# A change to a kernel

A Trainium2 kernel in Tile. Each change is traced through the code before it is run; then its result is given, and at the end why.

## The inputs

From the reference program:

~~~python
D_MODEL = 2048
BATCH = 1
SEQ = 256
DEPTH = 2
N_HEADS = 16
HEAD_DIM = D_MODEL // N_HEADS
D_FF = 4 * D_MODEL
N_META = 16
BLOCK = 128
N_A_LAYERS = DEPTH // 2
N_B_LAYERS = DEPTH - N_A_LAYERS
RMS_EPS = 1e-6
FGATE_BIAS_LO = 1.0
FGATE_BIAS_HI = 6.0
kernel_name = "yoco_fox_stickbreak_hybrid"
_drawn_inputs = setup_inputs
def setup_inputs(seed: int = 0) -> dict:
    key = jax.random.key(seed)
    ks = jax.random.split(key, 16)
    f32 = jnp.float32
    d_in_scale = D_MODEL ** -0.5
    x = jax.random.normal(ks[0], (BATCH, SEQ, D_MODEL), f32)
    meta_tokens = jax.random.normal(ks[1], (N_META, D_MODEL), f32)
    norm_attn = 1.0 + 0.02 * jax.random.normal(ks[2], (DEPTH, D_MODEL), f32)
    norm_mlp = 1.0 + 0.02 * jax.random.normal(ks[3], (DEPTH, D_MODEL), f32)
    w_up = jax.random.normal(ks[4], (DEPTH, D_MODEL, D_FF), f32) * d_in_scale
    w_down = jax.random.normal(ks[5], (DEPTH, D_FF, D_MODEL), f32) * (D_FF ** -0.5)
    fox_w_in = jax.random.normal(ks[6], (N_A_LAYERS, D_MODEL, 3 * D_MODEL + N_HEADS), f32) * d_in_scale
    fox_b_f = (jnp.linspace(FGATE_BIAS_LO, FGATE_BIAS_HI, N_HEADS, dtype=f32)[None, :]
               + 0.1 * jax.random.normal(ks[7], (N_A_LAYERS, N_HEADS), f32))
    fox_w_o = jax.random.normal(ks[8], (N_A_LAYERS, D_MODEL, D_MODEL), f32) * d_in_scale
    kv_norm = 1.0 + 0.02 * jax.random.normal(ks[9], (D_MODEL,), f32)
    w_kv = jax.random.normal(ks[10], (D_MODEL, 2 * D_MODEL), f32) * d_in_scale
    sb_w_q = jax.random.normal(ks[11], (N_B_LAYERS, D_MODEL, D_MODEL), f32) * d_in_scale
    sb_w_o = jax.random.normal(ks[12], (N_B_LAYERS, D_MODEL, D_MODEL), f32) * d_in_scale
    final_norm = 1.0 + 0.02 * jax.random.normal(ks[13], (D_MODEL,), f32)
    return {"x": x, "meta_tokens": meta_tokens, "norm_attn": norm_attn, "norm_mlp": norm_mlp,
            "w_up": w_up, "w_down": w_down, "fox_w_in": fox_w_in, "fox_b_f": fox_b_f,
            "fox_w_o": fox_w_o, "kv_norm": kv_norm, "w_kv": w_kv, "sb_w_q": sb_w_q,
            "sb_w_o": sb_w_o, "final_norm": final_norm}
def setup_inputs(seed=0):
    import zlib
    import numpy as np
    out = dict(_drawn_inputs(seed))
    spreads = {}
    factors = {'norm_attn': 4.969, 'kv_norm': 6.2, 'final_norm': 7.708, 'norm_mlp': 3.262}
    for name, (base, spread) in spreads.items():
        noise = np.random.default_rng([zlib.crc32(name.encode()), seed]).standard_normal(out[name].shape)
        drawn = base * np.exp(spread * noise) if base else spread * noise
        out[name] = __import__('jax').numpy.asarray(drawn.astype(out[name].dtype))
    for name, factor in factors.items():
        out[name] = (out[name] * factor).astype(out[name].dtype)
    return out
~~~

## The kernel

This version passes the check below.

~~~python
import math
from contextlib import ExitStack
import concourse.bass as bass
import concourse.tile as tile
from concourse import mybir
from concourse._compat import with_exitstack
from concourse.masks import make_identity
F32 = mybir.dt.float32
F32R = mybir.dt.float32r
AF = mybir.ActivationFunctionType
ALU = mybir.AluOpType
AX = mybir.AxisListType
P = 128
D = 2048
NC = D // P
M = 16
S = 256
T = M + S
EPS = 1e-6
BIG = 1.0e30
QSCALE = 1.0 / math.sqrt(P)
N_FF = 4
ROWS = {0: (48, 368), M: (0, 320)}
XROW = 640
G_A0, G_M0, G_KV, G_A1, G_M1, G_FIN = range(6)
@with_exitstack
def yoco_kernel(ctx: ExitStack, tc: tile.TileContext, hT_in, gains, b_f, w_f, w_qkv0, w_o0, w_up, w_dn,
                w_kv, w_q1, w_o1, outT):
    nc = tc.nc
    const = ctx.enter_context(tc.tile_pool(name="const", bufs=1))
    wraw = ctx.enter_context(tc.tile_pool(name="wraw", bufs=4))
    align = ctx.enter_context(tc.tile_pool(name="align", bufs=1))
    wspl = ctx.enter_context(tc.tile_pool(name="wspl", bufs=4))
    xs = ctx.enter_context(tc.tile_pool(name="xs", bufs=2))
    tmp = ctx.enter_context(tc.tile_pool(name="tmp", bufs=2))
    att = ctx.enter_context(tc.tile_pool(name="att", bufs=2))
    pacc = ctx.enter_context(tc.tile_pool(name="pacc", bufs=4, space=bass.MemoryType.PSUM))
    patt = ctx.enter_context(tc.tile_pool(name="patt", bufs=4, space=bass.MemoryType.PSUM))
    nc.scalar.preload_act_table_set("natural_log_exp_and_others")
    hT = const.tile([P, NC, T], F32, name="hT")
    g_sb = const.tile([P, 6, NC], F32, name="g_sb")
    bf_sb = const.tile([NC, 1], F32, name="bf_sb")
    mean_w = const.tile([P, P], F32, name="mean_w")
    nc.vector.memset(mean_w, 1.0 / D)
    idle = patt.tile([P, 512], F32, tag="patt", name="idle")
    for _ in range(9):
        nc.tensor.matmul(idle[:, :P], mean_w, mean_w, start=True, stop=True)
    ident = const.tile([P, P], F32, name="ident")
    make_identity(nc, ident)
    nones = const.tile([P, P], F32, name="nones")
    nc.vector.memset(nones, -1.0)
    nones_r = const.tile([P, P], F32R, name="nones_r")
    nc.vector.tensor_copy(nones_r, nones)
    ntri = const.tile([P, P], F32, name="ntri")
    nc.gpsimd.memset(ntri, -1.0)
    nc.gpsimd.affine_select(out=ntri, in_=ntri, compare_op=ALU.is_ge, fill=0.0, base=0,
                            pattern=[[-1, P]], channel_multiplier=1)
    ntri_r = const.tile([P, P], F32R, name="ntri_r")
    nc.vector.tensor_copy(ntri_r, ntri)
    maskA = const.tile([P, 416], F32, name="maskA")
    nc.gpsimd.memset(maskA, 0.0)
    nc.gpsimd.affine_select(out=maskA[:, 0:144], in_=maskA[:, 0:144], compare_op=ALU.is_ge, fill=BIG,
                            base=M, pattern=[[-1, 144]], channel_multiplier=1)
    nc.gpsimd.affine_select(out=maskA[:, 144:416], in_=maskA[:, 144:416], compare_op=ALU.is_ge, fill=BIG,
                            base=M + P, pattern=[[-1, T]], channel_multiplier=1)
    maskM = const.tile([P, 4, 32], F32, name="maskM")
    nc.gpsimd.memset(maskM, 0.0)
    nc.gpsimd.affine_select(out=maskM, in_=maskM, compare_op=ALU.is_ge, fill=BIG, base=0,
                            pattern=[[-32, 4], [-1, 32]], channel_multiplier=1)
    nc.gpsimd.affine_select(out=maskM, in_=maskM, compare_op=ALU.is_ge, fill=BIG, base=31,
                            pattern=[[32, 4], [0, 32]], channel_multiplier=-1)
    maskB = const.tile([P, 400], F32, name="maskB")
    nc.gpsimd.memset(maskB, 0.0)
    nc.gpsimd.affine_select(out=maskB[:, 0:256], in_=maskB[:, 0:256], compare_op=ALU.is_gt, fill=-BIG,
                            base=M, pattern=[[1, 256]], channel_multiplier=-1)
    nc.gpsimd.affine_select(out=maskB[:, 256:400], in_=maskB[:, 256:400], compare_op=ALU.is_gt, fill=-BIG,
                            base=0, pattern=[[1, 144]], channel_multiplier=-1)
    maskC = const.tile([P, 4, M], F32, name="maskC")
    nc.gpsimd.memset(maskC, 0.0)
    nc.gpsimd.affine_select(out=maskC, in_=maskC, compare_op=ALU.is_gt, fill=-BIG, base=M,
                            pattern=[[32, 4], [1, M]], channel_multiplier=-1)
    nc.gpsimd.affine_select(out=maskC, in_=maskC, compare_op=ALU.is_ge, fill=-BIG, base=-M,
                            pattern=[[-32, 4], [0, M]], channel_multiplier=1)
    maskD = const.tile([P, 8, M], F32, name="maskD")
    nc.gpsimd.memset(maskD, 1.0)
    nc.gpsimd.affine_select(out=maskD, in_=maskD, compare_op=ALU.is_ge, fill=0.0, base=0,
                            pattern=[[-M, 8], [0, M]], channel_multiplier=1)
    nc.gpsimd.affine_select(out=maskD, in_=maskD, compare_op=ALU.is_ge, fill=0.0, base=M - 1,
                            pattern=[[M, 8], [0, M]], channel_multiplier=-1)
    pad = align.tile([P, 32], F32, name="pad")
    nc.gpsimd.memset(pad, 0.0)
    eps_sb = pad[:, 31:32]
    nc.gpsimd.memset(eps_sb, EPS)
    class Split:
        def __init__(self, label, t0):
            n = T - t0
            self.t0 = t0
            rows = xs.tile([P, NC * XROW + 64], F32R, tag="x", name=f"x_{label}")
            hi, lo = ROWS[t0]
            rows = rows[:, hi:hi + NC * XROW].rearrange("p (c t) -> p c t", c=NC)
            d = lo - hi
            self.hi, self.lo = rows[:, :, :n], rows[:, :, d:d + n]
            if t0:
                self.wide = rows[:, :, :n + 6]
                nc.gpsimd.tensor_copy(rows[:, :, n:n + 6], pad[:, :6].unsqueeze(1).to_broadcast([P, NC, 6]))
    def split_chunk(sp, gi, c):
        g = g_sb[:, gi, c:c + 1]
        nc.scalar.activation(sp.hi[:, c], hT[:, c, sp.t0:], AF.Copy, scale=g)
        nc.vector.scalar_tensor_tensor(out=sp.lo[:, c], in0=hT[:, c, sp.t0:], scalar=g,
                                       in1=sp.hi[:, c].bitcast(F32), op0=ALU.mult, op1=ALU.subtract)
    class Norm:
        def __init__(self, label, t0):
            self.label, self.t0 = label, t0
            self.acc = tmp.tile([P, T], F32, tag="ssq", bufs=1, name=f"ssq_{label}")
        def add(self, c):
            t0 = self.t0
            if c == 0:
                nc.scalar.activation(self.acc[:, t0:], hT[:, c, t0:], AF.Square)
                return
            sq = tmp.tile([P, T], F32, tag="sq", name=f"sq_{self.label}_{c}")
            nc.scalar.activation(sq[:, t0:], hT[:, c, t0:], AF.Square)
            nc.vector.tensor_tensor(out=self.acc[:, t0:], in0=self.acc[:, t0:], in1=sq[:, t0:], op=ALU.add)
        def finish(self):
            n = T - self.t0
            ps = patt.tile([P, 512], F32, tag="patt", name=f"pms_{self.label}")
            nc.tensor.matmul(ps[:, :n], mean_w, self.acc[:, self.t0:], start=True, stop=True)
            a = tmp.tile([P, T], F32, tag="sq", name=f"rs_a_{self.label}")
            y = tmp.tile([P, T], F32, tag="rs_y", bufs=1, name=f"rs_y_{self.label}")
            t = tmp.tile([P, T], F32, tag="sq", name=f"rs_t_{self.label}")
            r = tmp.tile([P, T], F32, tag="rstd", name=f"rstd_{self.label}")
            nc.vector.tensor_scalar(a[:, :n], ps[:, :n], EPS, None, op0=ALU.add)
            nc.scalar.activation(y[:, :n], a[:, :n], AF.Ln)
            nc.scalar.activation(y[:, :n], y[:, :n], AF.Exp, scale=-0.5)
            nc.vector.tensor_tensor(out=t[:, :n], in0=y[:, :n], in1=y[:, :n], op=ALU.mult)
            nc.vector.tensor_tensor(out=t[:, :n], in0=t[:, :n], in1=a[:, :n], op=ALU.mult)
            nc.vector.tensor_scalar(t[:, :n], t[:, :n], -0.5, 1.5, op0=ALU.mult, op1=ALU.add)
            nc.vector.tensor_tensor(out=r[:, self.t0:], in0=y[:, :n], in1=t[:, :n], op=ALU.mult)
            return r
    uid = [0]
    queued, pinned = [], [False]
    def gemm_matmul(*args, **kw):
        ins = nc.tensor.matmul(*args, **kw).ins
        if queued and pinned[0]:
            tc.add_manual_dep(ins, queued[0].name, mybir.DependencyInfo(mybir.DependencyClass.NoSync,
                                                                        mybir.DependencyReason.DATA))
        queued[:] = [ins]
    def gemm_group(wblk, sp, t0, evac, before={}, after={}, load_x=None):
        uid[0] += 1
        u = uid[0]
        accs = [pacc.tile([P, 512], F32, tag="acc", name=f"acc_{u}_{m}") for m in range(4)]
        n = T - t0
        for kb in range(4):
            src_w = wblk[kb].rearrange("p (k c) -> p k c", k=4)
            if kb in before:
                before[kb]()
            piece = 1 if load_x is not None and kb < 2 else 2
            raws = [wraw.tile([P, 2, 512], F32, tag="raw", name=f"raw_{u}_{kb}_{hf}") for hf in range(2)]
            for k0 in range(0, 4, piece):
                if load_x is not None:
                    load_x(range(4 * kb + k0, 4 * kb + k0 + piece))
                if load_x is not None and kb == k0 == 0:
                    for c0 in (0, 256):
                        nc.scalar.dma_start(raws[0][:, 0, c0:c0 + 256], src_w[:, 0, c0:c0 + 256])
                else:
                    nc.sync.dma_start(raws[k0 // 2][:, k0 % 2:k0 % 2 + piece], src_w[:, k0:k0 + piece])
            parts = []
            for hf in range(2):
                whi, wlo = (wspl.tile([P, 2, 576], F32R, tag=f"w{x}", name=f"w{x}_{u}_{kb}_{hf}") for x in ("hi", "lo"))
                o = 16 if t0 else 0
                whi, wlo = whi[:, :, o:o + 512], wlo[:, :, o:o + 512]
                boxes = [(o, piece, 0, 512) for o in range(0, 2, piece)]
                if load_x is not None and kb == hf == 0:
                    boxes[:1] = [(0, 1, 0, 256), (0, 1, 256, 512)]
                for o, no, c0, c1 in boxes:
                    src = raws[hf][:, o:o + no, c0:c1]
                    hp, lp = whi[:, o:o + no, c0:c1], wlo[:, o:o + no, c0:c1]
                    on_act = nc.scalar.activation(hp, src, AF.Copy)
                    on_dve = nc.vector.tensor_tensor(out=lp, in0=src, in1=hp.bitcast(F32), op=ALU.subtract)
                parts.append((whi, wlo))
            if kb in after:
                with tc.issue_after(on_act.ins), tc.issue_after(on_dve.ins):
                    after[kb]()
            if load_x is not None and kb == 0:
                runs = [([kc], range(4)) for kc in range(4)]
            elif kb in (0, 3):
                runs = [(range(4), [m]) for m in range(4)]
            else:
                runs = [(range(2 * hf, 2 * hf + 2), range(4)) for hf in range(2)]
            pinned[0] = load_x is None
            for kcs, ms in runs:
                pairs = ((0, sp.hi), (0, sp.lo), (1, sp.hi))
                if t0:
                    products = [(kc, m, *pair) for pair in pairs for kc in kcs for m in ms]
                else:
                    products = [(kc, m, *pair) for m in ms for kc in kcs for pair in pairs]
                left = {m: 3 * len(kcs) for m in ms}
                wide = [(0, 0, 0), (1, 0, 1), (2, 1, 1)] if t0 and u % 4 == 1 else []
                for kc, m, part, x in products:
                    first, left[m] = kb == kc == 0 and left[m] == 3 * len(kcs), left[m] - 1
                    nw = n
                    if m == 3 and x is sp.hi and (kb, kc, part) in wide:
                        x, nw = sp.wide, n + 6
                    gemm_matmul(accs[m][:, :nw], parts[kc // 2][part][:, kc % 2, m * P:(m + 1) * P], x[:, 4 * kb + kc],
                                start=first, stop=kb == kc == 3 and left[m] == 0)
                if kb == 3:
                    for m in ms:
                        evac(m, accs[m][:, :n])
    def residual_add(c, acc, t0, t1=T):
        nc.vector.tensor_tensor(out=hT[:, c, t0:t1], in0=acc, in1=hT[:, c, t0:t1], op=ALU.add)
    norm = Norm("a0", 0)
    xa = Split("a0", 0)
    box = {}
    def load_x(chunks):
        c0, n = chunks[0], len(chunks)
        nc.sync.dma_start(hT[:, c0:c0 + n, :], hT_in[:, c0:c0 + n, :])
        if c0 == 0:
            nc.sync.dma_start(g_sb, gains)
        for c in chunks:
            split_chunk(xa, G_A0, c)
    def first_norm(kb):
        if kb == 1:
            box["wf"] = load_gates()
        for c in range(4 * kb, 4 * kb + 4):
            norm.add(c)
    fq_sb = const.tile([P, 2, NC], F32, name="fq_sb")
    fqm_sb = const.tile([P, 4], F32, name="fqm_sb")
    f_dram = tc.dram_tile([NC, T], F32, name="f_dram")
    def load_gates():
        nc.scalar.dma_start(bf_sb, b_f)
        wf_sb = att.tile([P, NC, NC], F32, tag="v_sb", name="wf_sb")
        wf = att.tile([P, NC, 2 * NC], F32R, tag="v_sb", name="wf")
        nc.scalar.dma_start(wf_sb, w_f)
        nc.scalar.activation(wf[:, :, :NC], wf_sb, AF.Copy)
        nc.vector.tensor_tensor(out=wf[:, :, NC:], in0=wf_sb, in1=wf[:, :, :NC].bitcast(F32), op=ALU.subtract)
        both = att.tile([P, P], F32, tag="pk", name="both")[:2 * NC, :NC]
        nc.vector.tensor_tensor(out=both, in0=ident[:2 * NC, :NC], in1=ident[:2 * NC, NC:2 * NC], op=ALU.add)
        return wf, both
    def gate_products():
        wf, _ = box["wf"]
        pf = box["pf"] = patt.tile([P, 512], F32, tag="patt", name="pf")
        for k in range(NC):
            nc.tensor.matmul(pf[:2 * NC, :T], wf[:, k, :], xa.hi[:, k], start=k == 0, stop=False)
            nc.tensor.matmul(pf[:2 * NC, :T], wf[:, k, :], xa.lo[:, k], start=False, stop=k == NC - 1)
    def forget_gates(rstd):
        parts = tmp.tile([P, T], F32, tag="relu", name="parts")[:2 * NC]
        nc.vector.tensor_tensor(out=parts, in0=box["pf"][:2 * NC, :T], in1=rstd[:2 * NC, :], op=ALU.mult)
        pf = patt.tile([P, 512], F32, tag="patt", name="pf_sum")
        nc.tensor.matmul(pf[:NC, :T], box["wf"][1], parts, start=True, stop=True)
        fx = tmp.tile([P, T], F32, tag="relu", name="fx")[:NC]
        fe = tmp.tile([P, T], F32, tag="u2", name="fe")[:NC]
        fc = tmp.tile([P, T], F32, tag="relu", name="fc")[:NC]
        nc.vector.tensor_scalar(fx, pf[:NC, :T], bf_sb, None, op0=ALU.add)
        nc.scalar.activation(fe, fx, AF.Abs)
        nc.scalar.activation(fe, fe, AF.Exp, scale=-1.0)
        nc.scalar.activation(fe, fe, AF.Ln, bias=1.0)
        nc.vector.scalar_tensor_tensor(out=fx, in0=fx, scalar=0.0, in1=fe, op0=ALU.min, op1=ALU.subtract)
        nc.vector.memset(fe, 0.0)
        nc.vector.tensor_tensor_scan(out=fc, data0=fx, data1=fe, initial=0.0, op0=ALU.add, op1=ALU.add)
        pf = patt.tile([P, 512], F32, tag="patt", name="pfq")
        for b in range(2):
            nc.tensor.transpose(pf[:, b * NC:(b + 1) * NC], fc[:, M + b * P:M + (b + 1) * P], ident[:NC, :NC])
        nc.vector.tensor_copy(fq_sb, pf[:, :2 * NC].rearrange("p (b h) -> p b h", b=2))
        nc.scalar.dma_start(f_dram, fc)
        for g in range(4):
            nc.scalar.dma_start(fqm_sb[:, g:g + 1], f_dram[4 * g:4 * g + 4, :32].rearrange("h (t o) -> h t o", o=1))
    def split(hl, src):
        nc.scalar.activation(hl[:, 0], src, AF.Copy)
        nc.vector.tensor_tensor(out=hl[:, 1], in0=src, in1=hl[:, 0].bitcast(F32), op=ALU.subtract)
    def token_major(vT, pr, t0, label):
        pv = patt.tile([P, 2, 2, P], F32, tag="patt", name=f"pv_{label}")
        for i in range(2):
            for b in range(2):
                nc.tensor.transpose(pv[:, i, b, :], vT[:, 2 * pr + i, t0 + b * P:t0 + b * P + P], ident)
        v0 = att.tile([P, 2, 2, P], F32R, tag="v_sb", name=f"v0_{label}")
        v1 = tmp.tile([P, T], F32, tag="u2", name=f"v1_{label}")[:, :2 * P].rearrange("p (i d) -> p i d", i=2)
        split(v0, pv[:, :, 0, :])
        nc.scalar.copy(v1, pv[:, :, 1, :])
        return v0, v1
    def by_parts(out, a, b, start, stop=False):
        for k, (i, j) in enumerate(((0, 0), (0, 1), (1, 0))):
            nc.tensor.matmul(out, a[i], b[j], start=start and k == 0, stop=stop and k == 2)
    def weighted(po, v0, p0, i):
        by_parts(po[:, i, :], [v0[:, k, i, :] for k in range(2)], [p0[:, k, i, :] for k in range(2)], i == 0)
    def packed(src, label):
        n = src.shape[2]
        t = att.tile([P, P], F32, tag="pk", name=f"pk_{label}")[:, :4 * n]
        nc.gpsimd.tensor_copy(t.rearrange("p (h t) -> p h t", h=4), src)
        return t
    def corners(a, b, label):
        t = att.tile([P, P], F32, tag="pk", name=f"pk_{label}")
        for i, src in enumerate((a, b)):
            nc.gpsimd.tensor_copy(t.rearrange("p (h c t) -> p h c t", h=4, c=2)[:, :, i, :], src)
        return t
    def put_split(sp, h, nh, t, n, src):
        hi, lo = (x[:, h:h + nh, t - sp.t0:t - sp.t0 + n] for x in (sp.hi, sp.lo))
        nc.scalar.activation(hi, src, AF.Copy)
        nc.vector.tensor_tensor(out=lo, in0=src, in1=hi.bitcast(F32), op=ALU.subtract)
    ao = Split("o0", 0)
    for g in range(4):
        qT = att.tile([P, 4, T], F32, tag="qT", bufs=4, name=f"qT0_{g}")
        kT = att.tile([P, 4, T], F32, tag="kT", bufs=1, name=f"kT0_{g}")
        vT = att.tile([P, 4, T], F32, tag="vT", bufs=1, name=f"vT0_{g}")
        def evac_q(m, acc, qT=qT):
            nc.vector.scalar_tensor_tensor(out=qT[:, m, :], in0=acc, scalar=-QSCALE, in1=box["rstd"],
                                           op0=ALU.mult, op1=ALU.mult)
        def evac_kv(m, acc, t):
            nc.vector.tensor_tensor(out=t[:, m, :], in0=acc, in1=box["rstd"], op=ALU.mult)
        if g == 0:
            gemm_group(w_qkv0[0], xa, 0, lambda m, acc, qT=qT: nc.scalar.copy(qT[:, m, :], acc),
                       after={kb: (lambda kb=kb: first_norm(kb)) for kb in range(4)}, load_x=load_x)
            gate_products()
            box["rstd"] = norm.finish()
            for m in range(4):
                evac_q(m, qT[:, m, :])
            forget_gates(box["rstd"])
        else:
            gemm_group(w_qkv0[3 * g], xa, 0, evac_q)
        fk = att.tile([P, 4, T], F32, tag="qT", bufs=4, name=f"fk_{g}")
        nc.scalar.dma_start(fk, f_dram[4 * g:4 * g + 4, :].unsqueeze(0).to_broadcast([P, 4, T]))
        s = att.tile([P, 4, 416], F32, tag="s", bufs=1, name=f"s_{g}")
        def decays(j):
            for i, (o, n) in enumerate(((0, 144), (144, T))):
                nc.vector.scalar_tensor_tensor(out=s[:, j, o:o + n], in0=fk[:, j, :n],
                                               scalar=fq_sb[:, i, 4 * g + j:4 * g + j + 1],
                                               in1=maskA[:, o:o + n], op0=ALU.subtract, op1=ALU.add)
        gemm_group(w_qkv0[3 * g + 1], xa, 0, lambda m, acc: evac_kv(m, acc, kT),
                   after={j: (lambda j=j: decays(j)) for j in range(4)})
        q2 = att.tile([P, 2, 4, P], F32R, tag="pp", bufs=3, name=f"q2_{g}")
        split(q2, qT[:, :, M + P:])
        for j in range(4):
            h = 4 * g + j
            ps = patt.tile([P, 512], F32, tag="patt", name=f"ps_{h}")
            put_split(ao, h, 1, 0, T, kT[:, j:j + 1, :])
            nc.tensor.matmul(ps[:, 0:144], qT[:, j, M:M + P], kT[:, j, :144], start=True, stop=True)
            by_parts(ps[:, 144:144 + T], [q2[:, k, j, :] for k in range(2)], [ao.hi[:, h], ao.lo[:, h]], True, True)
            st = att.tile([P, 4], F32, tag="st", name=f"st_{h}")
            for i, (o, n) in enumerate(((0, 144), (144, T))):
                nc.vector.tensor_tensor_reduce(out=s[:, j, o:o + n], in0=ps[:, o:o + n], in1=s[:, j, o:o + n],
                                               scale=1.0, scalar=3.0e38, op0=ALU.add, op1=ALU.min,
                                               accum_out=st[:, i:i + 1])
                nc.scalar.activation(s[:, j, o:o + n], s[:, j, o:o + n], AF.Exp, bias=st[:, i:i + 1], scale=-1.0,
                                     accum_out=st[:, 2 + i:3 + i])
            nc.vector.reciprocal(st[:, 2:4], st[:, 2:4])
            for i, (o, n) in enumerate(((0, 144), (144, T))):
                nc.vector.tensor_scalar(s[:, j, o:o + n], s[:, j, o:o + n], st[:, 2 + i:3 + i], None, op0=ALU.mult)
        ps = patt.tile([P, 512], F32, tag="patt", name=f"ps0_{g}")
        nc.tensor.matmul(ps[:, :P], packed(qT[:, :, :32], f"qm_{g}"), kT[:, :, :32], start=True, stop=True)
        s0 = att.tile([P, P], F32, tag="s0", name=f"s0_{g}")
        st = att.tile([P, 4], F32, tag="st", name=f"st0_{g}")
        nc.vector.scalar_tensor_tensor(out=s0.rearrange("p (h k) -> p h k", h=4), in0=fk[:, :, :32],
                                       scalar=fqm_sb[:, g:g + 1], in1=maskM, op0=ALU.subtract, op1=ALU.add)
        nc.vector.tensor_tensor_reduce(out=s0, in0=ps[:, :P], in1=s0, scale=1.0,
                                       scalar=3.0e38, op0=ALU.add, op1=ALU.min, accum_out=st[:, 0:1])
        nc.scalar.activation(s0, s0, AF.Exp, bias=st[:, 0:1], scale=-1.0, accum_out=st[:, 1:2])
        nc.vector.reciprocal(st[:, 1:2], st[:, 1:2])
        nc.vector.tensor_scalar(s0, s0, st[:, 1:2], None, op0=ALU.mult)
        pps = []
        for pr in range(2):
            p0 = att.tile([P, 2, 2, 256], F32R, tag="pp", bufs=3, name=f"p0_{g}_{pr}")
            p1 = tmp.tile([P, T], F32, tag="relu", name=f"p1_{g}_{pr}")[:, :2 * P].rearrange("p (i q) -> p i q", i=2)
            for i in range(2):
                j = 2 * pr + i
                pp = patt.tile([P, 512], F32, tag="patt", name=f"pp_{4 * g + j}")
                nc.tensor.transpose(pp[:, 0:P], s[:, j, 0:P], ident)
                nc.tensor.transpose(pp[:, P:2 * P], s[:, j, 144:144 + P], ident)
                nc.tensor.transpose(pp[:, 2 * P:3 * P], s[:, j, 144 + P:144 + 2 * P], ident)
                split(p0[:, :, i, :], pp[:, :2 * P])
                nc.vector.tensor_copy(p1[:, i, :], pp[:, 2 * P:3 * P])
            pps.append((p0, p1))
        pm = patt.tile([P, 512], F32, tag="patt", name=f"pm_{g}")
        nc.tensor.transpose(pm[:, 0:P], corners(s[:, :, P:144], s[:, :, 400:416], f"sm_{g}"), ident)
        nc.tensor.transpose(pm[:, P:2 * P], s0, ident)
        pm_sb = att.tile([P, 192], F32, tag="pm_sb", bufs=1, name=f"pm_sb_{g}")
        nc.vector.tensor_tensor(out=pm_sb[:, :P].rearrange("p (b q) -> p b q", q=M), in1=maskD, op=ALU.mult,
                                in0=pm[:, P - M:P].unsqueeze(1).to_broadcast([P, 8, M]))
        nc.scalar.copy(pm_sb[:, P:].rearrange("p (h q) -> p h q", h=4),
                       pm[:, P:2 * P].rearrange("p (h q) -> p h q", h=4)[:, :, :M])
        gemm_group(w_qkv0[3 * g + 2], xa, 0, lambda m, acc: evac_kv(m, acc, vT))
        pv = patt.tile([P, 512], F32, tag="patt", name=f"pvm_{g}")
        nc.tensor.transpose(pv[:, :P], packed(vT[:, :, 0:32], f"vm_{g}"), ident)
        nc.tensor.transpose(pv[:, P:2 * P], corners(vT[:, :, P:144], vT[:, :, 256:T], f"vc_{g}"), ident)
        vm_sb = att.tile([P, 2 * P], F32, tag="vm_sb", bufs=1, name=f"vm_sb_{g}")
        nc.scalar.copy(vm_sb, pv[:, :2 * P])
        po = patt.tile([P, 512], F32, tag="patt", name=f"pom_{g}")
        nc.tensor.matmul(po[:, :64], vm_sb[:, :P], pm_sb[:, P:], start=True, stop=True)
        nc.tensor.matmul(po[:, 64:192], vm_sb[:, P:], pm_sb[:, :P], start=True, stop=True)
        put_split(ao, 4 * g, 4, 0, M, po[:, :64].rearrange("p (h q) -> p h q", h=4))
        own = att.tile([P, 8, M], F32, tag="own", bufs=1, name=f"own0_{g}")
        nc.scalar.copy(own, po[:, 64:192].rearrange("p (c q) -> p c q", c=8))
        for pr in range(2):
            (v0, v1), (p0, p1) = token_major(vT, pr, 0, f"0_{g}_{pr}"), pps[pr]
            po = patt.tile([P, 2, 256], F32, tag="patt", name=f"po0_{g}_{pr}")
            for i in range(2):
                weighted(po, v0, p0, i)
                nc.tensor.matmul(po[:, i, P:], v1[:, i, :], p1[:, i, :], start=False, stop=i == 1)
            ends = po.rearrange("p i (c q) -> p (i c) q", c=2)[:, :, P - M:]
            nc.vector.tensor_tensor(out=ends, in0=ends, in1=own[:, 4 * pr:4 * pr + 4], op=ALU.add)
            put_split(ao, 4 * g + 2 * pr, 2, M, S, po)
    def out_proj(w, ao, t0, gi, label):
        norm = Norm(label, t0)
        xm = Split(label, t0)
        for g in range(4):
            def evac(m, acc, g=g):
                c = 4 * g + m
                residual_add(c, acc, t0)
                split_chunk(xm, gi, c)
                norm.add(c)
            gemm_group(w[g], ao, t0, evac)
        return xm, norm
    def mlp(layer, xm, norm, t0, last_evac):
        box = {}
        def get_rstd():
            box["r"] = norm.finish()
        for f in range(N_FF):
            u = Split(f"u{layer}_{f}", t0)
            for g in range(4):
                def evac(m, acc, g=g):
                    c = 4 * g + m
                    r = tmp.tile([P, T], F32, tag="relu", name=f"relu_{layer}_{f}_{c}")
                    u2 = tmp.tile([P, T], F32, tag="u2", name=f"u2_{layer}_{f}_{c}")
                    nc.vector.scalar_tensor_tensor(out=r[:, t0:], in0=acc, scalar=0.0, in1=box["r"][:, t0:],
                                                   op0=ALU.max, op1=ALU.mult)
                    nc.scalar.activation(u2[:, t0:], r[:, t0:], AF.Square)
                    nc.scalar.activation(u.hi[:, c], u2[:, t0:], AF.Copy)
                    nc.vector.tensor_tensor(out=u.lo[:, c], in0=u2[:, t0:], in1=u.hi[:, c].bitcast(F32),
                                            op=ALU.subtract)
                gemm_group(w_up[layer, f, g], xm, t0, evac, {2: get_rstd} if f == g == 0 else {})
            for g in range(4):
                def evac(m, acc, g=g):
                    if layer == 1 and f == N_FF - 1 and g == m == 3:
                        for b in range(2):
                            residual_add(NC - 1, acc[:, b * P:b * P + P], t0 + b * P, t0 + b * P + P)
                    else:
                        residual_add(4 * g + m, acc, t0)
                    if f == N_FF - 1:
                        last_evac(4 * g + m)
                gemm_group(w_dn[layer, f, g], u, t0, evac)
    xm, norm_m = out_proj(w_o0, ao, 0, G_M0, "m0")
    norm1 = Norm("a1", 0)
    def after_layer0(c):
        if c == 0:
            box["xq"] = Split("a1", M)
        split_chunk(box["xq"], G_A1, c)
        norm1.add(c)
    mlp(0, xm, norm_m, 0, after_layer0)
    xq = box["xq"]
    xc = Split("kv", 0)
    def get_rstd1():
        box["rstd"] = norm1.finish()
    qT1 = [att.tile([P, 4, T], F32, tag="qT", bufs=4, name=f"qT1_{g}") for g in range(4)]
    for g in range(4):
        def evac_q1(m, acc, g=g):
            q = qT1[g][:, m, :S]
            nc.vector.scalar_tensor_tensor(out=q, in0=acc, scalar=QSCALE, in1=box["rstd"][:, M:],
                                           op0=ALU.mult, op1=ALU.mult)
        def split_c(kb, g=g):
            for c in ([4 * kb + g - 1] if g < 3 else [4 * kb + 2, 4 * kb + 3]):
                split_chunk(xc, G_KV, c)
        gemm_group(w_q1[g], xq, M, evac_q1, {2: get_rstd1} if g == 0 else {},
                   after={kb: (lambda kb=kb: split_c(kb)) for kb in range(4)} if g else {})
    ao = Split("o1", M)
    for g in range(4):
        kT = att.tile([P, 4, T], F32, tag="kT", bufs=1, name=f"kT1_{g}")
        gemm_group(w_kv[2 * g], xc, 0, lambda m, acc: evac_kv(m, acc, kT))
        q = qT1[g]
        def softplus(e, z):
            nc.scalar.activation(e, z, AF.Abs)
            nc.scalar.activation(e, e, AF.Exp, scale=-1.0)
            nc.scalar.activation(e, e, AF.Ln, bias=1.0)
            nc.vector.scalar_tensor_tensor(out=e, in0=z, scalar=0.0, in1=e, op0=ALU.max, op1=ALU.add)
        pz = patt.tile([P, 512], F32, tag="patt", name=f"pzc_{g}")
        nc.tensor.matmul(pz[:, :64], packed(kT[:, :, 240:T], f"kc_{g}"), q[:, :, 240:S], start=True, stop=True)
        zc = att.tile([P, 64], F32, tag="s0", name=f"zc_{g}")
        ec = att.tile([P, 64], F32, tag="ec", name=f"ec_{g}")
        nc.vector.tensor_tensor(out=zc, in0=pz[:, :64], in1=maskC.rearrange("p h q -> p (h q)"), op=ALU.add)
        softplus(ec, zc)
        pt = patt.tile([P, 512], F32, tag="patt", name=f"ptc_{g}")
        nc.tensor.matmul(pt[:, :64], ntri, ec, start=True, stop=True)
        nc.tensor.matmul(pt[:, 64:128], nones, ec, start=True, stop=True)
        nc.vector.tensor_tensor(out=zc, in0=pt[:, :64], in1=zc, op=ALU.add)
        nc.scalar.activation(zc, zc, AF.Exp)
        sc = att.tile([P, 4, M], F32, tag="sc", name=f"sc_{g}")
        nc.vector.tensor_copy(sc, pt[:, 64:128].rearrange("p (h q) -> p h q", h=4))
        def pp_tile(dtype, name):
            t = att.tile([P, 2, 2, 256], dtype, tag="pp", bufs=3, name=name)
            return t.rearrange("p a i q -> p (a i q)")[:, :832].rearrange("p (i q) -> p i q", i=2)[:, :, :400]
        k0 = att.tile([P, 4, T], F32R, tag="vT", bufs=1, name=f"k0_{g}")
        k0 = k0.rearrange("p h t -> p (h t)")[:, :1024].rearrange("p (a h t) -> p a h t", a=2, h=4)
        split(k0, kT[:, :, 0:P])
        put_split(ao, 4 * g, 4, M, S, q[:, :, :S])
        z = att.tile([P, 4, 416], F32, tag="s", bufs=1, name=f"z_{g}")
        for pr in range(2):
            zp = z[:, 2 * pr:2 * pr + 2, :400]
            pa = patt.tile([P, 2, 256], F32, tag="patt", name=f"pza_{g}_{pr}")
            pb = patt.tile([P, 2, 256], F32, tag="patt", name=f"pzb_{g}_{pr}")
            for i in range(2):
                j = 2 * pr + i
                by_parts(pa[:, i, :], [k0[:, k, j, :] for k in range(2)],
                         [x[:, 4 * g + j] for x in (ao.hi, ao.lo)], True, True)
                nc.tensor.matmul(pb[:, i, :144], kT[:, j, P:2 * P], q[:, j, 112:S], start=True, stop=True)
            nc.vector.tensor_tensor(out=zp[:, :, 0:256], in0=pa, op=ALU.add,
                                    in1=maskB[:, 0:256].unsqueeze(1).to_broadcast([P, 2, 256]))
            nc.vector.tensor_tensor(out=zp[:, :, 256:400], in0=pb[:, :, :144], op=ALU.add,
                                    in1=maskB[:, 256:400].unsqueeze(1).to_broadcast([P, 2, 144]))
            e = pp_tile(F32, f"e_{g}_{pr}")
            e_hi = pp_tile(F32R, f"eh_{g}_{pr}")
            e_lo = pp_tile(F32R, f"el_{g}_{pr}")
            softplus(e, zp)
            nc.scalar.activation(e_hi, e, AF.Copy)
            nc.vector.tensor_tensor(out=e_lo, in0=e, in1=e_hi.bitcast(F32), op=ALU.subtract)
            pa = patt.tile([P, 2, 256], F32, tag="patt", name=f"pta_{g}_{pr}")
            pb = patt.tile([P, 2, 256], F32, tag="patt", name=f"ptb_{g}_{pr}")
            nc.tensor.matmul(pa, ntri_r, e_hi[:, :, 0:256], start=True, stop=False)
            nc.tensor.matmul(pa, ntri_r, e_lo[:, :, 0:256], start=False, stop=False)
            nc.tensor.matmul(pa[:, :, 112:], nones_r, e_hi[:, :, 256:400], start=False, stop=False)
            nc.tensor.matmul(pa[:, :, 112:], nones_r, e_lo[:, :, 256:400], start=False, stop=True)
            nc.tensor.matmul(pb[:, :, :144], ntri_r, e_hi[:, :, 256:400], start=True, stop=False)
            nc.tensor.matmul(pb[:, :, :144], ntri_r, e_lo[:, :, 256:400], start=False, stop=True)
            for t in (240, 384):
                nc.vector.tensor_tensor(out=zp[:, :, t:t + M], in0=zp[:, :, t:t + M],
                                        in1=sc[:, 2 * pr:2 * pr + 2, :], op=ALU.add)
            nc.vector.tensor_tensor(out=zp[:, :, 0:256], in0=pa, in1=zp[:, :, 0:256], op=ALU.add)
            nc.vector.tensor_tensor(out=zp[:, :, 256:400], in0=pb[:, :, :144], in1=zp[:, :, 256:400], op=ALU.add)
        ps = []
        for pr in range(2):
            zp = z[:, 2 * pr:2 * pr + 2, :400]
            nc.scalar.activation(zp, zp, AF.Exp)
            p0 = att.tile([P, 4, T], F32R, tag=("kT", "qT")[pr], bufs=(1, 4)[pr], name=f"p01_{g}_{pr}")
            p0 = p0.rearrange("p h t -> p (h t)")[:, :1024].rearrange("p (a i q) -> p a i q", a=2, i=2)
            split(p0, zp[:, :, 0:256])
            ps.append(p0)
        vT = att.tile([P, 4, T], F32, tag="vT", bufs=1, name=f"vT1_{g}")
        gemm_group(w_kv[2 * g + 1], xc, 0, lambda m, acc: evac_kv(m, acc, vT))
        pv = patt.tile([P, 512], F32, tag="patt", name=f"pvc_{g}")
        nc.tensor.transpose(pv[:, :P], packed(vT[:, :, 240:T], f"vc_{g}"), ident)
        vc_sb = att.tile([P, P], F32, tag="vm_sb", bufs=1, name=f"vc_sb_{g}")
        nc.scalar.copy(vc_sb, pv[:, :P])
        nc.tensor.matmul(pv[:, P:P + 64], vc_sb, zc, start=True, stop=True)
        own = att.tile([P, 8, M], F32, tag="own", bufs=1, name=f"own1_{g}")[:, :4]
        nc.scalar.copy(own, pv[:, P:P + 64].rearrange("p (h q) -> p h q", h=4))
        for pr in range(2):
            v0, v1 = token_major(vT, pr, 0, f"1_{g}_{pr}")
            po = patt.tile([P, 2, 256], F32, tag="patt", name=f"po1_{g}_{pr}")
            for i in range(2):
                j = 2 * pr + i
                weighted(po, v0, ps[pr], i)
                nc.tensor.matmul(po[:, i, 112:], v1[:, i, :], z[:, j, 256:400], start=False, stop=i == 1)
            nc.vector.tensor_tensor(out=po[:, :, 240:], in0=po[:, :, 240:], in1=own[:, 2 * pr:2 * pr + 2], op=ALU.add)
            put_split(ao, 4 * g + 2 * pr, 2, M, S, po)
    xm, norm_m = out_proj(w_o1, ao, M, G_M1, "m1")
    pms = patt.tile([P, 512], F32, tag="patt", name="pms_fin")
    box = {}
    def add_squares(src, first, last, parts=range(2)):
        for b in parts:
            nc.tensor.matmul(pms[:, b:b + 1], src[:, M + b * P:M + (b + 1) * P], mean_w[:, 0:1],
                             start=first and b == 0, stop=last and b == 1)
    normf = Norm("fin", M)
    def last_evac(c):
        if c < NC - 2:
            normf.add(c)
        else:
            if c == NC - 2:
                add_squares(normf.acc, True, False)
            sq = tmp.tile([P, T], F32, tag="sq", name=f"sq_fin_{c}")
            for b in [range(2)] if c < NC - 1 else [[0], [1]]:
                t = slice(M + b[0] * P, M + b[-1] * P + P)
                nc.scalar.activation(sq[:, t], hT[:, c, t], AF.Square)
                add_squares(sq, False, c == NC - 1, b)
        if c < NC - 1:
            nc.scalar.activation(hT[:, c, M:], hT[:, c, M:], AF.Copy, scale=g_sb[:, G_FIN, c:c + 1])
    mlp(1, xm, norm_m, M, last_evac)
    fin = tmp.tile([P, 4, 2], F32, tag="fin", bufs=1, name="fin")
    a, y, t, rs = (fin[:, i, :] for i in range(4))
    nc.scalar.activation(y, pms[:, :2], AF.Ln, bias=eps_sb)
    nc.scalar.activation(y, y, AF.Exp, scale=-0.5)
    nc.vector.tensor_scalar(a, pms[:, :2], EPS, None, op0=ALU.add)
    nc.vector.tensor_tensor(out=t, in0=y, in1=a, op=ALU.mult)
    nc.vector.scalar_tensor_tensor(out=t, in0=t, scalar=-0.5, in1=y, op0=ALU.mult, op1=ALU.mult)
    nc.vector.scalar_tensor_tensor(out=rs, in0=t, scalar=1.5, in1=y, op0=ALU.add, op1=ALU.mult)
    prs = []
    for i in range(2):
        pr = patt.tile([P, 512], F32, tag="patt", name=f"pr_fin_{i}")
        for b in range(2):
            nc.tensor.matmul(pr[:, b * P:(b + 1) * P], rs[:, b:b + 1].to_broadcast([P, P]), ident,
                             start=True, stop=True)
        prs.append(pr[:, :S])
    ob = xs.tile([P, NC * XROW + 64], F32, tag="x", name="ob")[:, :NC * XROW].rearrange("p (c t) -> p c t", c=NC)
    pr_sb = tmp.tile([P, T], F32, tag="relu", name="pr_sb")[:, :S]
    nc.scalar.copy(pr_sb, prs[1])
    for c, n in [(0, 2), (2, 2), (4, 2), (6, 2), (12, 2), (14, 1), (15, 1)]:
        if c == NC - 1:
            nc.vector.scalar_tensor_tensor(out=ob[:, c, :S], in0=hT[:, c, M:], scalar=g_sb[:, G_FIN, c:c + 1],
                                           in1=prs[0], op0=ALU.mult, op1=ALU.mult)
        else:
            nc.vector.tensor_tensor(out=ob[:, c:c + n, :S], in0=hT[:, c:c + n, M:], op=ALU.mult,
                                    in1=prs[0].unsqueeze(1).to_broadcast([P, n, S]))
        nc.sync.dma_start(outT[:, c:c + n, :], ob[:, c:c + n, :S])
    for c in (8, 10):
        nc.gpsimd.tensor_tensor(out=ob[:, c:c + 2, :S], in0=hT[:, c:c + 2, M:], op=ALU.mult,
                                in1=pr_sb.unsqueeze(1).to_broadcast([P, 2, S]))
        nc.scalar.dma_start(outT[:, c:c + 2, :], ob[:, c:c + 2, :S])
def _blocks(w):
    import numpy as np
    n = w.shape[1] // 512
    b = w.reshape(4, 4, P, n, 512).transpose(3, 0, 2, 1, 4)
    return np.ascontiguousarray(b).reshape(n, 4, P, 2048)
def _feature_major(a):
    return a.T.reshape(NC, P, a.shape[0]).transpose(1, 0, 2)
def kernel(x, meta_tokens, norm_attn, norm_mlp, w_up, w_down, fox_w_in, fox_b_f, fox_w_o, kv_norm, w_kv,
           sb_w_q, sb_w_o, final_norm):
    import numpy as np
    import concourse.bacc as bacc
    from concourse.bass_utils import run_bass_kernel_spmd
    f = np.asarray
    x, meta_tokens, norm_attn, norm_mlp = f(x), f(meta_tokens), f(norm_attn), f(norm_mlp)
    w_up, w_down, fox_w_in, w_kv = f(w_up), f(w_down), f(fox_w_in), f(w_kv)
    gains = np.stack([norm_attn[0], norm_mlp[0], f(kv_norm), norm_attn[1], norm_mlp[1], f(final_norm)])
    qkv = _blocks(fox_w_in[0][:, :3 * D]).reshape(3, 4, 4, P, 2048)
    kv = _blocks(w_kv).reshape(2, 4, 4, P, 2048)
    arrays = {
        "hT_in": _feature_major(np.concatenate([meta_tokens, x[0]], axis=0)),
        "gains": gains.reshape(6, NC, P).transpose(2, 0, 1),
        "b_f": f(fox_b_f).reshape(NC, 1),
        "w_f": fox_w_in[0][:, 3 * D:].reshape(NC, P, NC).transpose(1, 0, 2),
        "w_qkv0": qkv.transpose(1, 0, 2, 3, 4).reshape(12, 4, P, 2048),
        "w_o0": _blocks(f(fox_w_o)[0]),
        "w_up": np.stack([_blocks(w).reshape(4, 4, 4, P, 2048) for w in w_up]),
        "w_dn": np.stack([[_blocks(w[i * D:(i + 1) * D]) for i in range(N_FF)] for w in w_down]),
        "w_kv": kv.transpose(1, 0, 2, 3, 4).reshape(8, 4, P, 2048),
        "w_q1": _blocks(f(sb_w_q)[0]),
        "w_o1": _blocks(f(sb_w_o)[0]),
    }
    arrays = {k: np.ascontiguousarray(v) for k, v in arrays.items()}
    nc = bacc.Bacc("TRN2", target_bir_lowering=False, num_devices=1, dynamic_dma_scratch_size=1024)
    args = [nc.dram_tensor(k, v.shape, mybir.dt.from_np(v.dtype), kind="ExternalInput").ap()
            for k, v in arrays.items()]
    out = nc.dram_tensor("outT", (P, NC, S), F32, kind="ExternalOutput").ap()
    with tile.TileContext(nc, schedule_with_timeline_sim=True) as tc:
        yoco_kernel(tc, *args, out)
    r = run_bass_kernel_spmd(nc, [arrays], core_ids=[0])
    got = r.results[0]["outT"]
    return np.ascontiguousarray(got.transpose(2, 1, 0).reshape(1, S, D))
~~~

## The check

Each version is built for the chip and then run in the instruction-level simulator with its race detector on. The run must end, and the outputs must be finite and agree with the reference within bounds. A version can fail by a data race, a semaphore race, a deadlock, NaN or inf, wrong values, a read of memory that it has not written, or a refusal by the build. The simulator fills memory that was never written with NaN and refuses most reads of bytes that still belong to an earlier tile. Tile gives a tile its slot at its first write; tiles of one tag take their slots in the order in which the code first writes them, while other ready work may be reordered; a deadlock over slots is found when the kernel is built.

## Change 1, to the kernel above

~~~diff
--- before.py
+++ after.py
@@ -228,22 +228,24 @@
     def load_gates():
         nc.scalar.dma_start(bf_sb, b_f)
         wf_sb = att.tile([P, NC, NC], F32, tag="v_sb", name="wf_sb")
-        wf = att.tile([P, NC, 2 * NC], F32R, tag="v_sb", name="wf")
+        wf = att.tile([P, NC, NC], F32, tag="v_sb", name="wf")
         nc.scalar.dma_start(wf_sb, w_f)
-        nc.scalar.activation(wf[:, :, :NC], wf_sb, AF.Copy)
-        nc.vector.tensor_tensor(out=wf[:, :, NC:], in0=wf_sb, in1=wf[:, :, :NC].bitcast(F32), op=ALU.subtract)
-        both = att.tile([P, P], F32, tag="pk", name="both")[:2 * NC, :NC]
-        nc.vector.tensor_tensor(out=both, in0=ident[:2 * NC, :NC], in1=ident[:2 * NC, NC:2 * NC], op=ALU.add)
+        nc.vector.tensor_tensor(out=wf, in0=wf_sb, in1=g_sb[:, G_A0, :].unsqueeze(2).to_broadcast([P, NC, NC]), op=ALU.mult)
+        both = att.tile([P, P], F32, tag="pk", name="both")[:, :32]
+        nc.vector.tensor_tensor(out=both, in0=ident[:, :32], in1=ident[:, 32:64], op=ALU.add)
+        for i in (2, 3):
+            nc.vector.tensor_tensor(out=both, in0=both, in1=ident[:, 32 * i:32 * i + 32], op=ALU.add)
+        both = both[:, :NC]
         return wf, both
     def gate_products():
         wf, _ = box["wf"]
         pf = box["pf"] = patt.tile([P, 512], F32, tag="patt", name="pf")
         for k in range(NC):
-            nc.tensor.matmul(pf[:2 * NC, :T], wf[:, k, :], xa.hi[:, k], start=k == 0, stop=False)
-            nc.tensor.matmul(pf[:2 * NC, :T], wf[:, k, :], xa.lo[:, k], start=False, stop=k == NC - 1)
+            nc.tensor.matmul(pf[32 * (k % 4):32 * (k % 4) + NC, :T], wf[:, k, :], hT[:, k, :],
+                             start=k < 4, stop=k >= NC - 4)
     def forget_gates(rstd):
-        parts = tmp.tile([P, T], F32, tag="relu", name="parts")[:2 * NC]
-        nc.vector.tensor_tensor(out=parts, in0=box["pf"][:2 * NC, :T], in1=rstd[:2 * NC, :], op=ALU.mult)
+        parts = tmp.tile([P, T], F32, tag="relu", name="parts")
+        nc.vector.tensor_tensor(out=parts, in0=box["pf"][:, :T], in1=rstd, op=ALU.mult)
         pf = patt.tile([P, 512], F32, tag="patt", name="pf_sum")
         nc.tensor.matmul(pf[:NC, :T], box["wf"][1], parts, start=True, stop=True)
         fx = tmp.tile([P, T], F32, tag="relu", name="fx")[:NC]
~~~

### Trace

1. The hunks, in order.
- `load_gates`: `wf` goes from F32R `[P, NC, 2*NC]` to F32 `[P, NC, NC]`, tag `v_sb`, now `w_f * g_sb[:, G_A0, :]`. The hi/lo pair is dropped.
- `both`: now `[:, :32]` of a `pk` tile, summed from four 32-column slices of `ident`, then cut to `[:, :NC]`.
- `gate_products`: one F32 matmul per k, from `hT[:, k, :]`, into partitions `32*(k%4)` to `32*(k%4)+15` of `pf` (tag `patt`, one bank), with `start=k < 4, stop=k >= NC - 4`.
- `forget_gates`: `parts` keeps all 128 partitions, and the multiply reads `box["pf"][:, :T]` and all of `rstd`.

2. `wf`. It takes 16*16*4 = 1024 bytes per partition where the old one took 2048; the slot is sized by `v0`, 2*2*128*4 = 2048, so nothing grows. The writer is the vector multiply and the readers are the 16 matmuls. `g_sb[:, G_A0, :]` has shape [P, 16], indexed by chunk. `unsqueeze(2)` puts the broadcast on the head dimension, so `wf[p, k, h] = w_f[p, k, h] * g[p, k]`. Feature 128k+p carries gain (p, k), as in `split_chunk`. The old operands `xa.hi` and `xa.lo` carried the gain, and `hT` does not, so the gain is applied exactly once. `g_sb` is loaded in `load_x` when `c0 == 0`, and `load_gates` is called at kb == 1, which is later in the code. The value is right and the bytes are written under that name.

3. `hT` as the moving operand. Does anything alter it before the gate matmuls? `residual_add` first runs in `out_proj`, traced far later, and Tile orders that write after these reads. All 16 chunks are loaded over kb 0..3 of the first `gemm_group`, before `gate_products()`. Both matmul operands are plain F32, so the dtypes agree. T = 272 columns is 1088 bytes, inside one 2 KiB bank. This closes.

4. `both`. `ident[:, 0:32] + ident[:, 32:64] + ident[:, 64:96] + ident[:, 96:128]` gives `both[p, j] = 1` where p mod 32 == j. After `[:, :NC]`, j is 0..15. Rows with p mod 32 in 0..15 hold a single 1. Rows with p mod 32 in 16..31 are all zero. The in-place additions read and write identical addresses. Each of the 128 rows is written. As a stationary operand it is [128, 16], giving a 16-partition output, which matches `pf[:NC, :T]`.

5. Accumulation groups in `pf`.
- k=0: partitions 0..15, start. k=1: 32..47, start. k=2: 64..79, start. k=3: 96..111, start.
- k=4: 0..15, no start. k=9: 32..47, no start.
- k=12, 13, 14, 15: the four groups, stop.

Four groups are open in one bank. Does one start destroy another's bits? The Trainium skill's PSUM page states that `first_mm` clears the bank only on the 32-partition quadrants written, and that groups in different quadrants are independent. Each group has its own quadrant, so k=4 adds onto k=0. Each output starts at 0, 32, 64 or 96, the positions the skill's TensorE page gives for column tiles. All contract over K=128, so there is a single row tile, and the row-tile collision does not apply. The sums are right on the partitions that are named.

6. The reader of `pf`. `nc.vector.tensor_tensor(out=parts, in0=box["pf"][:, :T], in1=rstd, op=ALU.mult)` covers partitions 0..127. Who writes partitions 16..31, 48..63, 80..95 and 112..127?
- The writers of this tile are exactly the 16 matmuls above. The highest partition in each quadrant is 32q + 15, for q = 0..3.
- There is no memset of `pf` and no other access to it.
- Could the matmul fill its whole quadrant? The PSUM page says that on the inactive partitions of a written quadrant the bit is set and the data are left untouched. The data bytes therefore stay as they were.

So 64 of the 128 partitions, over 272 columns, are read without any write in this tile.

7. What those bytes hold. `patt` has four slots, and first writes by tag are in code order: `idle`, then `pf`, then `pms_a0`. Only `idle[:, :P]` was written before, columns 0..127 of one slot.
- If `pf` gets another slot, all the gap bytes were never written and hold the NaN fill.
- If it gets the slot of `idle`, columns 0..127 of the gaps still belong to `idle`, and columns 128..271 were never written.

Either choice has the vector multiply read bytes that `pf` never got.

8. Could the zero rows of `both` rescue it? They act only in the later matmul `nc.tensor.matmul(pf[:NC, :T], box["wf"][1], parts, ...)`. The read in the multiply has already happened, and 0 times NaN is NaN, which is summed over the contraction into all 16 heads. The zeros do not mask it. Before the change, both sides of the multiply were cut to `[:2 * NC]`, and the matmuls wrote all 32 of those partitions, so the gap is new.

9. `rstd` and `parts`. `finish` multiplies with the full `mean_w`, so `ps` has 128 partitions and `r[:, 0:]` is complete for t0 = 0. `parts` in tag `relu` is [P, T] as before. The later `fx`, `fe`, `fc` and `pfq` are not altered. These close.

10. Weighing. Engine placement, start flags, gain and space all hold. The certain fault, on every schedule, is the first vector instruction of `forget_gates`, reading partitions 16..31 of each quadrant of `pf`, which nothing wrote. NaN downstream is the consequence of the same read, so the unwritten read is met first. The forecast is a failure by a read of unwritten memory, with NaN as the other name the same event could get.

Verdict before the run: it reads memory that it has not written, or goes out of bounds (chance of passing: 4 in 100).

### Result

The version read memory that it had not written, or went out of bounds.

~~~text
RuntimeError: Attempt to read data for psum tensor pf_525 (id: 6) accessed memory that's partially uninitialized
~~~

## Trying a fix

Steps 6 and 7 found this fault: `pf_525` is the tile `pf`, a PSUM tensor, and "partially uninitialized" names its partitions 16..31 of each quadrant. The gate matmuls must write all 32 partitions of their quadrants; zero weight columns supply this and keep the four column tiles.

~~~diff
--- before.py
+++ after.py
@@ -229,7 +229,8 @@
         nc.scalar.dma_start(bf_sb, b_f)
         wf_sb = att.tile([P, NC, NC], F32, tag="v_sb", name="wf_sb")
-        wf = att.tile([P, NC, NC], F32, tag="v_sb", name="wf")
+        wf = att.tile([P, NC, 2 * NC], F32, tag="v_sb", name="wf")
+        nc.vector.memset(wf[:, :, NC:], 0.0)
         nc.scalar.dma_start(wf_sb, w_f)
-        nc.vector.tensor_tensor(out=wf, in0=wf_sb, in1=g_sb[:, G_A0, :].unsqueeze(2).to_broadcast([P, NC, NC]), op=ALU.mult)
+        nc.vector.tensor_tensor(out=wf[:, :, :NC], in0=wf_sb, in1=g_sb[:, G_A0, :].unsqueeze(2).to_broadcast([P, NC, NC]), op=ALU.mult)
         both = att.tile([P, P], F32, tag="pk", name="both")[:, :32]
         nc.vector.tensor_tensor(out=both, in0=ident[:, :32], in1=ident[:, 32:64], op=ALU.add)
@@ -242,5 +243,5 @@
         pf = box["pf"] = patt.tile([P, 512], F32, tag="patt", name="pf")
         for k in range(NC):
-            nc.tensor.matmul(pf[32 * (k % 4):32 * (k % 4) + NC, :T], wf[:, k, :], hT[:, k, :],
+            nc.tensor.matmul(pf[32 * (k % 4):32 * (k % 4) + 32, :T], wf[:, k, :], hT[:, k, :],
                              start=k < 4, stop=k >= NC - 4)
     def forget_gates(rstd):
~~~

Each matmul now writes 32 partitions, so the four groups cover all 128 before the multiply. The gap rows become finite zeros, which `both` weights by zero. `wf` takes 16*32*4 = 2048 bytes, exactly the old slot size, and both column halves are written before use. The remaining risk is a second fault in the four open groups of one bank, which the first read could have hidden; separate quadrants make that unlikely. Chance of passing: 90 in 100.

The patched version passed the check.

The pass confirms the cause and shows no second fault in the four open groups; the patched version was not run on a chip. The patch cures: the multiply reads written sums or zeros. It gives up nothing of the change, at the price of one memset and 16 zero columns per chunk. The message names no partitions; "names its partitions 16..31" comes from the code. "must write all 32" is too strong: zeroing `pf` before its matmuls would also serve.

## Why change 1 failed

The rule that decides the case is that a vector instruction's read may touch only bytes already written; it comes from the check and the message. That a matmul leaves the data of inactive partitions untouched is from the PSUM page of the Trainium skill. Before the change, 32 weight columns and the cut to `[:2 * NC]` on the multiply kept writes and reads equal.

On a chip (not run) the gaps hold whatever PSUM held before. The zero rows of `both` remove finite leftovers, but 0 times a leftover NaN or inf would reach every head. Harm therefore depends on earlier contents.

The trace in hindsight. Step 6 decided it and holds, and its count is right: 4 × 16 = 64 partitions over 272 columns are unwritten. Step 8 rightly saw that the zero rows of `both` act after the read.

The result settles the order left partly open in step 10: the read is refused before any NaN is reported. Step 7 did not need to know which slot `pf` took. The patched version keeps the four groups in four quadrants and the gain folded into `wf`, and its pass agrees with steps 2 and 5 in the simulator.

To carry over. When matmuls are packed into 32-partition quadrants with fewer than 32 output columns each, compare the partitions they write with those the evacuating instruction reads; zero rows in a later stationary operand do not initialise the gaps.
